# A change to a kernel

A Trainium2 kernel in raw Bass for eight cores. Each change is traced through the code before it is run; then its result is given, and at the end why.

## The inputs

From the reference program:

~~~python
D_MODEL = 1024
BATCH = 1
SEQ = 1024
DEPTH = 1
GMLP_WIDTH = D_MODEL
GMLP_GROUPS = 8
GMLP_GROUP_DIM = GMLP_WIDTH // GMLP_GROUPS
GMLP_CHUNK = 128
HGRN_HEADS = 8
HGRN_DK = 128
HGRN_DV = D_MODEL // HGRN_HEADS
HGRN_KEY_WIDTH = HGRN_HEADS * HGRN_DK
HGRN_VAL_WIDTH = HGRN_HEADS * HGRN_DV
HGRN_CHUNK = 64
HGRN_SCALE = HGRN_DK ** -0.5
N_BRANCHES = 2
D_FF = -(-(8 * D_MODEL) // (3 * 256)) * 256
IN_SIZES = (GMLP_WIDTH, GMLP_WIDTH, HGRN_KEY_WIDTH, HGRN_KEY_WIDTH,
            HGRN_VAL_WIDTH, HGRN_VAL_WIDTH, D_MODEL, D_MODEL)
IN_WIDTH = sum(IN_SIZES)
NORM_EPS = 1e-6
kernel_name = "gmlp_hgrn2_gated_hybrid_block"
_drawn_inputs = setup_inputs
def setup_inputs(seed: int = 0) -> dict:
    key = jax.random.key(seed)
    ks = jax.random.split(key, 16)
    f32 = jnp.float32
    def normal(k, shape, scale):
        return jax.random.normal(k, shape, f32) * scale
    return {
        "x": normal(ks[0], (BATCH, SEQ, D_MODEL), 1.0),
        "norm_mix_g": 1.0 + normal(ks[1], (DEPTH, D_MODEL), 0.05),
        "w_in": normal(ks[2], (DEPTH, D_MODEL, IN_WIDTH), D_MODEL ** -0.5),
        "gmlp_ln_g": 1.0 + normal(ks[3], (DEPTH, GMLP_WIDTH), 0.05),
        "gmlp_ln_b": normal(ks[4], (DEPTH, GMLP_WIDTH), 0.02),
        "gmlp_w_s": normal(ks[5], (DEPTH, GMLP_GROUPS, GMLP_CHUNK, GMLP_CHUNK), GMLP_CHUNK ** -0.5),
        "gmlp_b_s": 1.0 + normal(ks[6], (DEPTH, GMLP_GROUPS, GMLP_CHUNK), 0.1),
        "hgrn_lb_table": normal(ks[7], (DEPTH + 1, HGRN_KEY_WIDTH), 0.5),
        "hgrn_norm_g": 1.0 + normal(ks[8], (DEPTH, HGRN_DV * HGRN_HEADS), 0.05),
        "w_branch_a": normal(ks[9], (DEPTH, GMLP_WIDTH, D_MODEL), GMLP_WIDTH ** -0.5),
        "w_branch_b": normal(ks[10], (DEPTH, HGRN_VAL_WIDTH, D_MODEL), HGRN_VAL_WIDTH ** -0.5),
        "w_out": normal(ks[11], (DEPTH, D_MODEL, D_MODEL), D_MODEL ** -0.5),
        "norm_ffn_g": 1.0 + normal(ks[12], (DEPTH, D_MODEL), 0.05),
        "w_gate_up": normal(ks[13], (DEPTH, D_MODEL, 2 * D_FF), D_MODEL ** -0.5),
        "w_down": normal(ks[14], (DEPTH, D_FF, D_MODEL), D_FF ** -0.5),
        "norm_final_g": 1.0 + normal(ks[15], (D_MODEL,), 0.05),
    }
def setup_inputs(seed=0):
    import zlib
    import numpy as np
    out = dict(_drawn_inputs(seed))
    spreads = {}
    factors = {'gmlp_ln_g': 4.974,
     'gmlp_ln_b': 24.535,
     'hgrn_norm_g': 3.755,
     'gmlp_b_s': 2.959,
     'norm_ffn_g': 2.784}
    for name, (base, spread) in spreads.items():
        noise = np.random.default_rng([zlib.crc32(name.encode()), seed]).standard_normal(out[name].shape)
        drawn = base * np.exp(spread * noise) if base else spread * noise
        out[name] = __import__('jax').numpy.asarray(drawn.astype(out[name].dtype))
    for name, factor in factors.items():
        out[name] = (out[name] * factor).astype(out[name].dtype)
    return out
~~~

## The kernel

This version passes the check below. Parts that the changes do not touch are left out, as marked.

~~~python
from contextlib import ExitStack
import concourse.bass as bass
from concourse import mybir
F32 = mybir.dt.float32
F32R = mybir.dt.float32r
I32 = mybir.dt.int32
ACT = mybir.ActivationFunctionType
ALU = mybir.AluOpType
AX = mybir.AxisListType
P = 128
CORES = 8
T = 1024
OWN = T // CORES
PAST = T - OWN
assert OWN == P
D = 1024
KC = D // P
H = 512
HEADS = 8
NPC = PAST // P
CH = 64
D_FF = -(-(8 * D) // (3 * 256)) * 256
FC = D_FF // P
NGU = -(-D_FF // H)
GU_LAST = D_FF - (NGU - 1) * H
EPS = 1e-6
DK_SCALE = float(P) ** -0.5
HB = HEADS // 2
UNITS = (["F0", "F1"] + [f"F{h}" for h in range(2, HEADS)] + ["V0", "q", "g", "ga", "v", "u", "gb", "V1", "wa", "wb", "wo"]
         + [f"gu{j}" for j in range(NGU)] + ["down"])
OWN_UNITS = ("q", "g", "ga", "v", "u", "gb")
LATE_UNITS = UNITS[UNITS.index("wa"):]
# ... lines 33 to 42 left out
PAIRS = {
# ... lines 44 to 47 left out
def pieces(unit, s):
# ... lines 49 to 54 left out
    return [(s, H * half, H, half) for half in (0, 1)]
def steps_of(unit, first=0, last=None):
    n = KC if unit[0] in "FV" else tiles_of(unit)
    return [(unit, s) for s in range(first, n if last is None else last)]
def woven(own, gates):
    steps = []
    for k in range(KC):
        steps += own[:2] if k == 0 else own[k + 1:k + 2]
        steps.append(gates[k])
    return steps
STEPS = (
# ... lines 66 to 71 left out
def act_steps(j):
    after = UNITS[UNITS.index(f"gu{j}") + 1]
    n = tiles_of(after)
    return [(after, 0), (after, 6), (after, 7)] if n > 7 else [(after, 0), (after, n - 1), ("down", 1)]
def tiles_at(unit, s):
    if unit == "F01":
        return [("F0", 0), ("F1", 0)]
    return [(unit, 0 if unit[0] == "F" else s // 2 if unit[0] == "V" else s)]
TILE, TILE_NAMES = {}, []
FROM_STEP, TO_STEP = [], []
for _i, (_u, _s) in enumerate(STEPS):
    for _name in tiles_at(_u, _s):
        if _name not in TILE:
            TILE[_name] = len(TILE_NAMES)
            TILE_NAMES.append(_name)
            FROM_STEP.append(_i)
            TO_STEP.append(_i)
        TO_STEP[TILE[_name]] = _i
N_TILES = len(TILE_NAMES)
DONE = [0] * N_TILES
for _n, _t in enumerate(sorted(range(N_TILES), key=lambda t: (TO_STEP[t], t))):
    DONE[_t] = _n + 1
def done(unit, last=None):
    return DONE[TILE[unit, tiles_of(unit) - 1 if last is None else last]]
RAW_SLOTS, HI_SLOTS = 6, 4
LATE_SLOTS = 2 * KC
LATE_HI_OF = (1, 2, 1, 2)
LATE_RAW, LATE_HI = {}, {}
for _s, _n in enumerate(LATE_HI_OF):
    LATE_RAW.update({RAW_SLOTS + len(LATE_RAW) + _i: _s for _i in range(4 - _n)})
    LATE_HI.update({HI_SLOTS + len(LATE_HI) + _i: _s for _i in range(_n)})
LOADS = [("x", 0), ("w", 0), ("w", 1)] + [("x", _k) for _k in range(1, KC)] + [("w", _t) for _t in range(2, N_TILES)]
STREAM = ([("x", 0), ("head", 0), ("head", 1), ("x", 1), ("w", 0), ("w", 1)] + [("x", _k) for _k in range(2, KC)]
          + [("w", _t) for _t in range(2, N_TILES)])
def place(wanted, slots, late):
    free_at = {s: (-1, s) for s in range(slots)}
    free_at.update({s: (STEPS.index(("V1", 2 * tile + 1)), s) for s, tile in late.items()})
    before, had, placed = {}, {}, {}
    for load in wanted:
        kind, t = load
        begin, end = (0, t / KC) if kind == "x" else (FROM_STEP[t], TO_STEP[t])
        s = min(free_at, key=lambda s: free_at[s])
        assert free_at[s][0] < max(begin, 1), (load, s)
        had[s] = had.get(s, 0) + 1
        placed[load] = (s, before.get(s), had[s])
        before[s] = load
        free_at[s] = (end, s)
    return placed
RAW_PLACE = place(LOADS, RAW_SLOTS, LATE_RAW)
HI_PLACE = place([load for load in LOADS if load[0] == "w"], HI_SLOTS, LATE_HI)
def raw_slot(t):
    return RAW_PLACE["w", t][0]
def hi_slot(t):
    return HI_PLACE["w", t][0]
EARLY = 3
SPLITS_AT = [[] for _ in STEPS]
_at = 0
for _t in range(EARLY, N_TILES):
    _slot, _before, _ = HI_PLACE["w", _t]
    _free = (TO_STEP[_before[1]] if _before else STEPS.index(("V1", 2 * LATE_HI[_slot] + 1)) if _slot in LATE_HI
             else KC - 1)
    _at = max(_at, _free + 1)
    assert _at <= FROM_STEP[_t]
    SPLITS_AT[_at].append(_t)
READ_ACT = [0, 2, 4, 6, 7]
READ_DVE = [1, 3, 5]
V_MIX, V_LB0, V_LB1, V_FFN, V_BS = range(5)
ROW_LN_G, ROW_LN_B, ROW_HGRN = range(3)
HEAD_COLS = 2 * P
BEHIND = 4
WARM_UP = 14
R_HEADS, R_LN, R_FFN, R_FIN = (0, 2), 1, 3, 4
def build(nc, x_t, x_own, w_stream, vectors, rows, final_row, w_spatial, rms_row, out):
    with ExitStack() as ctx:
        def sb(name, shape, dt=F32):
            return ctx.enter_context(nc.sbuf_tensor(name, shape, dt))
        def overlay(*wanted):
            with ExitStack() as late:
                return [late.enter_context(nc.sbuf_tensor(*w)) for w in wanted]
        def sem(name):
            return ctx.enter_context(nc.semaphore(name))
        vecs = sb("vecs", [P, 5, KC])
# ... lines 154 to 161 left out
        inv_ffn = sb("inv_ffn", [P, 1])
        raw, low = [], []
        for i in range(RAW_SLOTS):
            low += overlay((f"w_lo{i}", [P, D], F32R))
            raw.append(sb(f"raw{i}", [P, D]))
        w_hi = [sb(f"w_hi{i}", [P, D], F32R) for i in range(HI_SLOTS)]
        lie = overlay(*[(f"late_raw{i}", [P, D], F32) for i in range(LATE_SLOTS)])
        lie_r = overlay(*[(f"late_split{i}", [P, D], F32R) for i in range(LATE_SLOTS)])
        h_hi, h_lo = sb("h_hi", [P, KC, T], F32R), sb("h_lo", [P, KC, T], F32R)
        for s in range(KC // 2):
            four = (2 * s, 2 * s + 1, KC + 2 * s, KC + 2 * s + 1)
            raw += [lie[i] for i in four[LATE_HI_OF[s]:]]
            low += [lie_r[i] for i in four[LATE_HI_OF[s]:]]
            w_hi += [lie_r[i] for i in four[:LATE_HI_OF[s]]]
        v_norm, mixed, ln_b, u_gate = overlay(*[(n, [P, D], F32) for n in ("v_norm", "mixed", "ln_b", "u_gate")])
        ln_g = mixed
        x1_hi, x1_lo, silu0, silu1, act0, act1 = overlay(
            ("x1_hi", [P, KC, P], F32R), ("x1_lo", [P, KC, P], F32R),
            ("silu0", [P, H], F32), ("silu1", [P, H], F32), ("act0", [P, H], F32), ("act1", [P, H], F32))
        values = sb("values", [P, KC, H])
        ssq, squares0, squares1 = overlay(("ssq", [P, T], F32), ("squares0", [P, T], F32), ("squares1", [P, T], F32))
        rms_ve, rms_t = squares0, squares1
        m_hi, m_lo, resid = overlay(("m_hi", [P, KC, P], F32R), ("m_lo", [P, KC, P], F32R), ("resid", [P, D], F32))
        k_tok = sb("k_tok", [P, HB, NPC, P])
        act_hi, act_lo = overlay(("act_hi", [P, FC, P], F32R), ("act_lo", [P, FC, P], F32R))
        logf, cum, key, k_mid, q_mid, exp_cum, q_sc, scores, keep, o_tok = (
            sb(n, [P, HB, P]) for n in ("logf", "cum", "key", "k_mid", "q_mid", "exp_cum", "q_sc", "scores", "keep",
                                        "o_tok"))
        k_end, q_cum = sb("k_end", [P, HB, CH]), sb("q_cum", [P, HB, CH])
        o_sq = logf
        (gate_b,) = overlay(("gate_b", [P, D], F32))
        fgt = [sb(f"fgt{i}", [P, T]) for i in range(2)]
        decay = sb("decay", [P, 1 + PAST])
        (ya_gated,) = overlay(("ya_gated", [P, D], F32))
        inv_rms = sb("inv_rms", [P, T])
        (final_g,) = overlay(("final_g", [P, D], F32))
        f_own = sb("f_own", [P, HEADS, P])
        state = sb("state", [P, HB, P])
        qry = sb("qry", [P, HEADS, P])
        s_gate = sb("s_gate", [P, D])
        q_tok = s_gate
        (spatial,) = overlay(("spatial", [P, D], F32))
        a_hi, a_lo = sb("a_hi", [P, KC, P], F32R), sb("a_lo", [P, KC, P], F32R)
        o_hi, o_lo = [None, None], [None, None]
        o_hi[0], o_lo[0] = sb("o_hi0", [P, HB, P], F32R), sb("o_lo0", [P, HB, P], F32R)
        (gate_a,) = overlay(("gate_a", [P, D], F32))
        (hgrn_g,) = overlay(("hgrn_g", [P, D], F32))
        o_hi[1], o_lo[1] = sb("o_hi1", [P, HB, P], F32R), sb("o_lo1", [P, HB, P], F32R)
        warm = sb("warm", [P, 1])
        proj = [ctx.enter_context(nc.psum_tensor(f"proj{i}", [P, 2 * H], F32)) for i in range(2)]
        ps_a = ctx.enter_context(nc.psum_tensor("ps_a", [P, 2 * H], F32))
        ps_b = ctx.enter_context(nc.psum_tensor("ps_b", [P, 2 * H], F32))
        raw_loaded = [sem(f"raw_loaded{i}") for i in range(RAW_SLOTS + len(LATE_RAW))]
        vec_loaded, ln_loaded, late_loaded, out_stored = (
            sem("vec_loaded"), sem("ln_loaded"), sem("late_loaded"), sem("out_stored"))
        w_hi_ready, w_lo_ready, tiles_done = sem("w_hi_ready"), sem("w_lo_ready"), sem("tiles_done")
        head_loaded = [sem("head_loaded0"), sem("head_loaded1")]
        head_hi_ready, head_lo_ready = sem("head_hi_ready"), sem("head_lo_ready")
        const_ready, pool_const, lb_exp, lb_step = sem("const_ready"), sem("pool_const"), sem("lb_exp"), sem("lb_step")
        h_hi_ready, h_lo_ready, sq_ready, ssq_step = (
            sem("h_hi_ready"), sem("h_lo_ready"), sem("sq_ready"), sem("ssq_step"))
        root_step, root_guess = sem("root_step"), sem("root_guess")
        inv_ready, row_done, row_step, row_guess = sem("inv_ready"), sem("row_done"), sem("row_step"), sem("row_guess")
        row_stored, tok_loaded = sem("row_stored"), sem("tok_loaded")
        v_bank_done, v_read_act, v_read_dve = sem("v_bank_done"), sem("v_read_act"), sem("v_read_dve")
        f_copied = sem("f_copied")
        f_scaled, f_sig, f_own_ready, f_ready, decay_ready, k_ready = (
            sem("f_scaled"), sem("f_sig"), sem("f_own_ready"), sem("f_ready"), sem("decay_ready"), sem("k_ready"))
        k_turned, k_tok_ready, ds_done, state_ready = (
            sem("k_turned"), sem("k_tok_ready"), sem("ds_done"), sem("state_ready"))
        own_read = sem("own_read")
        bn_step, ln_step, z_ready, mixed_done, mix_ready, a_ready, a_turned, a_hi_ready, a_lo_ready = (
            sem("bn_step"), sem("ln_step"), sem("z_ready"), sem("mixed_done"), sem("mix_ready"), sem("a_ready"),
            sem("a_turned"), sem("a_hi_ready"), sem("a_lo_ready"))
        s_gate_ready = sem("s_gate_ready")
        q_turned, qry_ready, mask_ready = sem("q_turned"), sem("qry_ready"), sem("mask_ready")
        logf_ready, key_ready, cum_ready, mid_ready, exp_ready = (
            sem("logf_ready"), sem("key_ready"), sem("cum_ready"), sem("mid_ready"), sem("exp_ready"))
# ... lines 240 to 254 left out
        def f32(ap):
            return ap.bitcast(F32)
        def by_head(ap2d):
            return ap2d.rearrange("p (h n) -> p h n", n=P)
        def halved(ap, b):
            return ap[:, H * b:H * b + H]
        def heads_of(b):
            return slice(HB * b, HB * b + HB)
        def v_bank(c):
            return halved([proj[0], ps_a, ps_b, proj[1]][c // 2], c % 2)
        def proj_of(unit):
            if unit in ("F0", "F1"):
                return [ps_b, proj[1]][int(unit[1])]
            if unit[0] == "F":
                return proj[1]
            return proj[LATE_UNITS.index(unit) % 2 if unit in LATE_UNITS else 0]
        def squares_of(k):
            return [squares0, squares1][k % 2]
        def w_lo(t):
            return low[raw_slot(t)]
        def act_bank(j):
            return halved([ps_a, ps_b][j // 2 % 2], j % 2)
        def block_width(j):
            return GU_LAST if j == NGU - 1 else H
        @block.sync
        def _(sp):
            for kind, t in STREAM:
                if kind == "head":
                    sp.dma_start(raw[raw_slot(t)][:, 0:HEAD_COLS], w_stream[t, :, 0:HEAD_COLS]).then_inc(head_loaded[t], 16)
                    continue
                slot, before, _count = RAW_PLACE[kind, t]
                if before and before[0] == "x":
                    sp.wait_ge(sq_ready, before[1] + 1)
                    sp.wait_ge(h_lo_ready, before[1] + 1)
                elif before:
                    sp.wait_ge(tiles_done, DONE[before[1]])
                elif slot in LATE_RAW:
                    sp.wait_ge(tiles_done, done("V1", LATE_RAW[slot]))
                src = x_t[:, t, :] if kind == "x" else w_stream[t]
                cols = slice(HEAD_COLS if kind == "w" and t < 2 else 0, D)
                sp.dma_start(raw[slot][:, cols], src[:, cols]).then_inc(raw_loaded[slot], 16)
            for b in range(2):
                sp.wait_ge([out_ready, out1_ready][b], 1)
                sp.dma_start(halved(out, b), halved(resid, b)).then_inc(out_stored, 16)
            sp.wait_ge(out_stored, 32)
        @block.gpsimd
        def _(pool):
            nc.gpsimd.memset(ones[:], 1.0).then_inc(const_ready, 1)
            nc.gpsimd.memset(zero[:], 0.0).then_inc(const_ready, 1)
            nc.gpsimd.memset(decay[:, 0:1], 1.0).then_inc(const_ready, 1)
            nc.gpsimd.memset(ident[:], 0.0).then_inc(pool_const, 1)
            nc.gpsimd.memset(causal[:], 1.0).then_inc(pool_const, 1)
            pool.wait_ge(pool_const, 2)
            nc.gpsimd.affine_select(out=ident[:], in_=ident[:], compare_op=ALU.not_equal, fill=1.0, base=0,
                                    pattern=[[1, P]], channel_multiplier=-1).then_inc(const_ready, 1)
            nc.gpsimd.affine_select(out=causal[:], in_=causal[:], compare_op=ALU.is_ge, fill=0.0, base=0,
                                    pattern=[[1, P]], channel_multiplier=-1).then_inc(pool_const, 1)
            pool.wait_ge(pool_const, 3)
            nc.gpsimd.memset(causal[0:CH, CH:P], 0.0).then_inc(const_ready, 1)
            nc.gpsimd.memset(keep[:], 1.0).then_inc(pool_const, 1)
            nc.gpsimd.memset(scores[:], 0.0).then_inc(mask_ready, 1)
            pool.wait_ge(pool_const, 4)
            nc.gpsimd.memset(keep[:].rearrange("p h (c t) -> p (h c) t", t=CH)[:, :, 0:1], 0.0).then_inc(mask_ready, 1)
            pool.wait_ge(row_step, 4)
            pool.dma_start(rms_row, inv_rms[0:1, :]).then_inc(row_stored, 16)
            pool.wait_ge(row_stored, 16)
            pool.dma_start(inv_tok[:], rms_row.rearrange("o (c p) -> p (o c)", p=P), allow_slow_non_contiguous=True
                           ).then_inc(tok_loaded, 16)
            pool.dma_start(spatial[:], w_spatial).then_inc(ln_loaded, 16)
            pool.dma_start(hgrn_g[:], rows[ROW_HGRN:ROW_HGRN + 1, :].broadcast_to([P, D])).then_inc(ln_loaded, 16)
            pool.wait_ge(ln_loaded, 32)
            nc.gpsimd.affine_select(out=by_head(spatial[:]), in_=by_head(spatial[:]), compare_op=ALU.is_ge, fill=0.0,
                                    base=0, pattern=[[0, KC], [1, P]], channel_multiplier=-1).then_inc(const_ready, 1)
            pool.wait_ge(own_read, OWN_UNITS.index("g") + 1)
            nc.gpsimd.tensor_tensor(s_gate[:], s_gate[:], hgrn_g[:], ALU.mult).then_inc(s_gate_ready, 1)
            pool.wait_ge(o_done, 1)
            pool.dma_start(ln_g[:], rows[ROW_LN_G:ROW_LN_G + 1, :].broadcast_to([P, D])).then_inc(ln_loaded, 16)
            pool.dma_start(ln_b[:], rows[ROW_LN_B:ROW_LN_B + 1, :].broadcast_to([P, D])).then_inc(ln_loaded, 16)
            pool.wait_ge(ln_loaded, 64)
            pool.wait_ge(ln_step, 1)
            nc.gpsimd.tensor_tensor(v_norm[:], v_norm[:], ln_g[:], ALU.mult).then_inc(ln_step, 1)
            pool.wait_ge(ln_step, 2)
            nc.gpsimd.tensor_tensor(v_norm[:], v_norm[:], ln_b[:], ALU.add).then_inc(z_ready, 1)
            pool.wait_ge(ds_done, 2)
            pool.wait_ge(key_ready, 2)
            pool.wait_ge(logf_ready, 2)
            pool.dma_start(resid[:], x_own).then_inc(late_loaded, 16)
            pool.dma_start(final_g[:], final_row.broadcast_to([P, D])).then_inc(late_loaded, 16)
        @block.scalar
        def _(act):
            def split_hi(t):
                slot, _before, count = RAW_PLACE["w", t]
                act.wait_ge(raw_loaded[slot], 16 * count)
                h, before, _count = HI_PLACE["w", t]
                if before:
                    act.wait_ge(tiles_done, DONE[before[1]])
                elif h in LATE_HI:
                    act.wait_ge(tiles_done, done("V1", LATE_HI[h]))
                hi, src = w_hi[h], raw[slot]
                cols = slice(HEAD_COLS if t < 2 else 0, D)
                nc.scalar.copy(hi[:, cols], src[:, cols]).then_inc(w_hi_ready, 1)
            def split_head(t):
                act.wait_ge(head_loaded[t], 16)
                nc.scalar.copy(w_hi[hi_slot(t)][:, 0:HEAD_COLS], raw[raw_slot(t)][:, 0:HEAD_COLS]).then_inc(head_hi_ready, 1)
            def split_x(k):
                slot, _before, count = RAW_PLACE["x", k]
                act.wait_ge(raw_loaded[slot], 16 * count)
                nc.scalar.activation(h_hi[:, k, :], raw[slot][:], ACT.Copy, scale=vecs[:, V_MIX, k:k + 1]
                                     ).then_inc(h_hi_ready, 1)
            def square_x(k):
                if k >= 3:
                    act.wait_ge(ssq_step, k - 2)
                nc.scalar.activation((squares_of(k) if k else ssq)[:], raw[RAW_PLACE["x", k][0]][:], ACT.Square
                                     ).then_inc(sq_ready, 1)
            def guess(n, out, ve):
                act.wait_ge(root_step, 4 * n + 1)
                nc.scalar.activation(out, ve, ACT.Abs_reciprocal_sqrt).then_inc(root_guess, 1)
            def read_values(half):
# ... lines 373 to 376 left out
                for c in READ_ACT:
                    if c < KC - 1:
                        act.wait_ge(v_bank_done, (KC - 1) * half + c + 1)
                    else:
                        act.wait_ge(tiles_done, done(f"V{half}"))
                    nc.scalar.activation(values[:, c, :], v_bank(c), ACT.Copy, scale=1.0 if c else inv_tok[:, 0:1]
                                         ).then_inc(v_read_act, 1)
            def copy_f(h):
                act.wait_ge(tiles_done, done(f"F{h}"))
                nc.scalar.copy(fgt[h][:], proj_of(f"F{h}")[:]).then_inc(f_copied, 1)
            def sigmoid_f(h):
                act.wait_ge(f_scaled, h + 1)
                nc.scalar.activation(fgt[h % 2][:], fgt[h % 2][:], ACT.Sigmoid).then_inc(f_sig, 1)
            def read_own(unit, out, func, scale):
                act.wait_ge(tiles_done, done(unit))
                act.wait_ge(inv_ready, 1)
                if unit == "ga":
                    act.wait_ge(s_gate_ready, 1)
                elif unit == "v":
                    act.wait_ge(o_done, 1)
                nc.scalar.activation(out, proj_of(unit)[:], func, scale=scale).then_inc(own_read, 1)
            def keep_state(b):
                act.wait_ge(ds_done, b + 1)
                if b:
                    act.wait_ge(o_done, b)
                nc.scalar.copy(state[:], by_head(halved(ps_b, 0))).then_inc(state_ready, 1)
            def log_f(b):
                act.wait_ge(f_own_ready, HB * b + HB)
                nc.scalar.activation(logf[:], f_own[:, heads_of(b), :], ACT.Ln).then_inc(logf_ready, 1)
            def exps(b):
                act.wait_ge(mid_ready, 2 * b + 2)
                if b:
                    act.wait_ge(diag_done, b)
                nc.scalar.activation(k_mid[:], q_mid[:], ACT.Exp, scale=-1.0).then_inc(exp_ready, 1)
                act.wait_ge(exp_ready, 4 * b + 1)
                nc.scalar.activation(q_mid[:], q_mid[:], ACT.Exp).then_inc(exp_ready, 1)
# ... lines 413 to 416 left out
            def copy_cross(b):
                act.wait_ge(cross_done, b + 1)
                act.wait_ge(diag_ready, b + 1)
                nc.scalar.copy(scores[0:CH, :, CH:P],
                               ps_a[0:CH, 0:HB * CH].rearrange("p (h t) -> p h t", t=CH)).then_inc(cross_ready, 1)
            def square_o(b):
                act.wait_ge(o_done, b + 1)
                act.wait_ge(cum_ready, b + 1)
                nc.scalar.activation(o_sq[:], by_head(halved(ps_b, 0)), ACT.Square).then_inc(o_sq_ready, 1)
            def split_turned(out, bank, turned, count, ready):
                act.wait_ge(turned, count)
                nc.scalar.copy(out, by_head(bank)).then_inc(ready, 1)
            def split_x1(b):
                act.wait_ge(x1_turned, b + 1)
                for c in range(4 * b, 4 * b + 4):
                    last = nc.scalar.activation(x1_hi[:, c, :], ps_b[:, P * c:P * c + P], ACT.Copy,
                                                scale=vecs[:, V_FFN, c:c + 1])
                last.then_inc(x1_hi_ready, 1)
            def silu_block(j):
                unit, w = f"gu{j}", block_width(j)
                act.wait_ge(tiles_done, done(unit))
                act.wait_ge(root_step, 4 * R_FFN + 4)
                if j >= 2:
                    act.wait_ge(act_ready, j - 1)
                nc.scalar.activation([silu0, silu1][j % 2][:, 0:w], proj_of(unit)[:, 0:w], ACT.Silu,
                                     scale=inv_ffn[:]).then_inc(silu_ready, 1)
            def split_act(j):
                n = block_width(j) // P
                split_turned(act_hi[:, 4 * j:4 * j + n, :], act_bank(j)[:, 0:n * P], act_turned, j + 1, act_hi_ready)
            act.dma_start(vecs[:], vectors).then_inc(vec_loaded, 16)
            act.wait_ge(const_ready, 2)
            nc.scalar.activation(warm[:], zero[:], ACT.Exp)
            for kind, t in STREAM[:KC + EARLY + 2]:
                if (kind, t) == ("x", 0):
                    act.wait_ge(vec_loaded, 16)
                if kind == "head":
                    split_head(t)
                elif kind == "x":
                    split_x(t)
                    if t:
                        square_x(t - 1)
                else:
                    split_hi(t)
                if (kind, t) == ("x", 1):
                    act.wait_ge(lb_step, 2)
                    nc.scalar.activation(lb_tmp[:, 1:3, :], lb_tmp[:, 1:3, :], ACT.Exp).then_inc(lb_exp, 1)
                if (kind, t) == ("w", 2):
                    square_x(KC - 1)
            own0 = inv_tok[:, 0:1]
            for i, (unit, s) in enumerate(STEPS):
                at = (unit, s)
                if at == ("V0", 0):
                    copy_f(1)
# ... lines 470 to 474 left out
                elif at == ("F2", 6):
                    read_own("q", q_tok[:], ACT.Copy, inv_q[:])
                elif at == ("F3", 6):
                    read_own("g", s_gate[:], ACT.Silu, own0)
# ... lines 479 to 558 left out
            act.wait_ge(x2_gained, 1)
            nc.scalar.activation(halved(resid, 0), halved(resid, 0), ACT.Copy, scale=small_r[:, 0:1]
                                 ).then_inc(out_ready, 1)
        @block.vector
        def _(dve):
            def split_lo(t):
                hi, lo, src = w_hi[hi_slot(t)], w_lo(t), raw[raw_slot(t)]
                rest = slice(HEAD_COLS if t < 2 else 0, D)
                dve.wait_ge(w_hi_ready, t + 1)
                nc.vector.tensor_tensor(lo[:, rest], src[:, rest], f32(hi[:, rest]), ALU.subtract
                                        ).then_inc(w_lo_ready, 1)
            def split_head(t):
                hi, lo, src = (a[:, 0:HEAD_COLS] for a in (w_hi[hi_slot(t)], w_lo(t), raw[raw_slot(t)]))
                dve.wait_ge(head_hi_ready, t + 1)
                nc.vector.tensor_tensor(lo, src, f32(hi), ALU.subtract).then_inc(head_lo_ready, 1)
            def split_x(k):
                dve.wait_ge(h_hi_ready, k + 1)
                nc.vector.scalar_tensor_tensor(out=h_lo[:, k, :], in0=raw[RAW_PLACE["x", k][0]][:],
                                               scalar=vecs[:, V_MIX, k:k + 1], in1=f32(h_hi[:, k, :]),
                                               op0=ALU.mult, op1=ALU.subtract).then_inc(h_lo_ready, 1)
            def add_squares(k):
                dve.wait_ge(sq_ready, k + 1)
                if k > 1:
                    dve.wait_ge(ssq_step, k - 1)
                nc.vector.tensor_tensor(ssq[:], ssq[:], squares_of(k)[:], ALU.add).then_inc(ssq_step, 1)
            def refine(n, r, ve, tmp):
                dve.wait_ge(root_guess, n + 1)
                nc.vector.tensor_tensor(tmp, r, r, ALU.mult).then_inc(root_step, 1)
                dve.wait_ge(root_step, 4 * n + 2)
# ... lines 588 to 593 left out
            def lower_bounds():
                dve.wait_ge(vec_loaded, 16)
                nc.vector.tensor_tensor(lb_tmp[:, 0, :], vecs[:, V_LB0, :], vecs[:, V_LB1, :], ALU.max
                                        ).then_inc(lb_step, 1)
                dve.wait_ge(lb_step, 1)
                nc.vector.tensor_tensor(lb_tmp[:, 1:3, :], vecs[:, V_LB0:V_LB1 + 1, :],
                                        lb_tmp[:, 0:1, :].broadcast_to([P, 2, KC]), ALU.subtract).then_inc(lb_step, 1)
            def lower_bounds_end():
                dve.wait_ge(lb_exp, 1)
# ... lines 603 to 616 left out
            def mean_squares():
                dve.wait_ge(row_done, 1)
                nc.vector.tensor_scalar(rms_ve[:], ps_a[:], 1.0 / D, EPS, ALU.mult, ALU.add).then_inc(row_step, 1)
# ... lines 620 to 628 left out
            def query_scale():
                dve.wait_ge(tok_loaded, 16)
                nc.vector.tensor_scalar(inv_q[:], inv_tok[:, 0:1], DK_SCALE, None, ALU.mult).then_inc(inv_ready, 1)
            def scale_f(h):
                if h < 2:
# ... lines 634 to 666 left out
            def ln_stats():
# ... lines 668 to 672 left out
                dve.wait_ge(bn_step, 3)
                nc.vector.tensor_scalar(small_ve[:, 0:1], mean_var[:, 1:2], EPS, None, ALU.add).then_inc(root_step, 1)
            def ln_apply():
                refine(R_LN, small_r[:, 0:1], small_ve[:, 0:1], small_t[:, 0:1])
                nc.vector.tensor_scalar(v_norm[:], v_norm[:], mean_var[:, 0:1], small_r[:, 0:1],
                                        ALU.subtract, ALU.mult).then_inc(ln_step, 1)
            def add_spatial_bias():
                dve.wait_ge(mixed_done, 1)
                dve.wait_ge(ln_step, 2)
                nc.vector.tensor_tensor(by_head(mixed[:]), by_head(ps_b[:]),
                                        vecs[:, V_BS, :, None].broadcast_to([P, KC, P]), ALU.add).then_inc(mix_ready, 1)
            def gate_u():
                dve.wait_ge(mix_ready, 1)
                dve.wait_ge(own_read, OWN_UNITS.index("u") + 1)
                nc.vector.tensor_tensor(u_gate[:], u_gate[:], mixed[:], ALU.mult).then_inc(a_ready, 1)
            def split_turned(out, bank, hi, hi_ready, count, ready):
                dve.wait_ge(hi_ready, count)
                nc.vector.tensor_tensor(out, by_head(bank), f32(hi), ALU.subtract).then_inc(ready, 1)
            def split_x1(b):
                dve.wait_ge(x1_hi_ready, b + 1)
# ... lines 693 to 697 left out
            def by_chunk(t):
                return t[:].rearrange("p h (c t) -> p (h c) t", t=CH)
            def own_sums(b):
# ... lines 701 to 713 left out
                nc.vector.tensor_tensor(by_chunk(q_mid), by_chunk(cum),
                                        by_chunk(cum)[:, :, CH // 2 - 1:CH // 2].broadcast_to([P, 2 * HB, CH]),
                                        ALU.subtract).then_inc(mid_ready, 1)
                nc.vector.tensor_tensor(k_end[:], cum[:, :, CH - 1:CH].broadcast_to([P, HB, CH]), cum[:, :, 0:CH],
                                        ALU.subtract).then_inc(mid_ready, 1)
            def own_keys(b):
                hs = heads_of(b)
# ... lines 721 to 754 left out
            def head_norm_end(b):
                refine(R_HEADS[b], small_r[:], small_ve[:], small_t[:])
                dve.wait_ge(o_gated, b + 1)
                nc.vector.tensor_tensor(o_tok[:], o_tok[:], small_r[:, :, None].broadcast_to([P, HB, P]), ALU.mult
                                        ).then_inc(o_ready, 1)
            def gate_ya():
                dve.wait_ge(tiles_done, done("wa"))
                dve.wait_ge(own_read, OWN_UNITS.index("ga") + 1)
                nc.vector.tensor_tensor(ya_gated[:], proj_of("wa")[:], gate_a[:], ALU.mult).then_inc(ya_ready, 1)
            def merge(b):
                dve.wait_ge(tiles_done, done("wb") - (0 if b else 3))
# ... lines 766 to 772 left out
            def add_residual(b):
                dve.wait_ge(tiles_done, done("wo") - (0 if b else 3))
                dve.wait_ge(late_loaded, 32)
                nc.vector.tensor_tensor(halved(resid, b), halved(proj_of("wo"), b), halved(resid, b), ALU.add
                                        ).then_inc(x1_ready, 1)
            def row_stats(b, ready, n):
                dve.wait_ge(ready, b + 1)
                nc.vector.bn_stats(stats[:, b, :], halved(resid, b)).then_inc(bn_step, 1)
            def row_mean_square(n):
# ... lines 782 to 786 left out
                dve.wait_ge(ms_ready, n + 1)
                nc.vector.tensor_scalar(small_ve[:, 0:1], small_t[:, 0:1], EPS, None, ALU.add).then_inc(root_step, 1)
            def ffn_norm():
                refine_to = small_r[:, 0:1]
# ... lines 791 to 799 left out
            def hidden(j):
                unit, w = f"gu{j}", block_width(j)
                dve.wait_ge(silu_ready, j + 1)
                if j >= 2:
                    dve.wait_ge(act_turned, j - 1)
                nc.vector.scalar_tensor_tensor(out=[act0, act1][j % 2][:, 0:w], in0=proj_of(unit)[:, H:H + w],
                                               scalar=inv_ffn[:], in1=[silu0, silu1][j % 2][:, 0:w],
                                               op0=ALU.mult, op1=ALU.mult).then_inc(act_ready, 1)
            def split_act(j):
                n = block_width(j) // P
                ks = slice(4 * j, 4 * j + n)
                split_turned(act_lo[:, ks, :], act_bank(j)[:, 0:n * P], act_hi[:, ks, :], act_hi_ready, j + 1,
                             act_lo_ready)
            def add_ffn(b):
                dve.wait_ge(tiles_done, done("down", FC // 2 * (b + 1) - 1))
                nc.vector.tensor_tensor(halved(resid, b), halved(proj_of("down"), b), halved(resid, b), ALU.add
                                        ).then_inc(x2_ready, 1)
            lower_bounds()
            for kind, t in STREAM[:KC + EARLY + 2]:
                if kind == "head":
                    split_head(t)
                elif kind == "x":
                    split_x(t)
                    if 2 <= t < KC - 1:
                        add_squares(t - 1)
                else:
                    split_lo(t)
                if (kind, t) == ("x", 3):
                    lower_bounds_end()
                if (kind, t) == ("w", 2):
                    add_squares(KC - 2)
                    add_squares(KC - 1)
            for i, (unit, s) in enumerate(STEPS):
                at = (unit, s)
                ahead = STEPS[min(i + BEHIND, len(STEPS) - 1)]
                if at == ("V0", 0):
                    mean_squares()
# ... lines 837 to 966 left out
        def _(pe):
            def wait_tile(t):
                pe.wait_ge(w_hi_ready, t + 1)
                pe.wait_ge(w_lo_ready, t + 1)
            def wait_v_read(half, c):
                order = READ_ACT if c in READ_ACT else READ_DVE
                pe.wait_ge(v_read_act if c in READ_ACT else v_read_dve, len(order) * half + order.index(c) + 1)
            def value_step(half, k):
                t = TILE[f"V{half}", k // 2]
                wait_tile(t)
                hi, lo = w_hi[hi_slot(t)], w_lo(t)
                def product(c, k):
                    if k == 0:
                        wait_bank(c)
                    tok, w = slice(P * c, P * c + P), slice(H * (k % 2), H * (k % 2) + H)
                    nc.tensor.matmul(v_bank(c), h_hi[:, k, tok], hi[:, w], start=(k == 0), stop=False)
                    nc.tensor.matmul(v_bank(c), h_hi[:, k, tok], lo[:, w], start=False, stop=False)
                    return nc.tensor.matmul(v_bank(c), h_lo[:, k, tok], hi[:, w], start=False, stop=(k == KC - 1))
                def wait_bank(c):
                    if half and c == 0:
                        pe.wait_ge(own_read, len(OWN_UNITS))
                    elif c == 2:
                        if half:
                            pe.wait_ge(k_tok_ready, 7)
                        else:
                            pe.wait_ge(row_step, 1)
                    elif c == 4:
                        if half:
                            pe.wait_ge(a_lo_ready, 1)
                        else:
                            pe.wait_ge(f_copied, 2)
                    elif c == 6:
                        if half:
                            pe.wait_ge(f_scaled, HEADS)
                        else:
                            pe.wait_ge(f_copied, 1)
                for c in (0, 1, 6, 7, 4, 5, 2, 3) if half == 0 and k == 0 else range(KC):
                    last = product(c, k)
                    if k == KC - 1 and c < KC - 1:
                        last.then_inc(v_bank_done, 1)
                    if half == 0 and k == 0 and c == 6:
                        sum_squares()
                if k % 2:
                    last.then_inc(tiles_done, 1)
            def wait_free(unit):
                after_values = {"q": (0, (0, 1)), "F2": (0, (6, 7)), "wa": (1, (0, 1)), "wb": (1, (6, 7))}
                if unit in after_values:
                    half, chunks = after_values[unit]
                    for c in chunks:
                        wait_v_read(half, c)
                elif unit in OWN_UNITS[1:]:
                    pe.wait_ge(own_read, OWN_UNITS.index(unit))
                elif unit[0] == "F" and unit not in ("F0", "F1"):
                    pe.wait_ge(f_scaled, int(unit[1:]))
                elif unit == "wo":
                    pe.wait_ge(ya_ready, 1)
                elif unit == "gu0":
                    pe.wait_ge(yb_ready, 2)
                elif unit == "gu1":
                    pe.wait_ge(x1_ready, 2)
                elif unit in LATE_UNITS:
                    pe.wait_ge(act_ready, int(LATE_UNITS[LATE_UNITS.index(unit) - 2][2:]) + 1)
            def forget_step(h, k):
                t = TILE[f"F{h}", 0]
                if h < 2 and k == 0:
                    pe.wait_ge(head_hi_ready, h + 1)
                    pe.wait_ge(head_lo_ready, h + 1)
                elif k == (HEAD_COLS // P if h < 2 else 0):
                    wait_tile(t)
                if k == 0:
                    wait_free(f"F{h}")
                if h < 2:
                    pe.wait_ge(h_hi_ready, k + 1)
                    pe.wait_ge(h_lo_ready, k + 1)
                out, ws = proj_of(f"F{h}"), slice(P * k, P * k + P)
                hi, lo = w_hi[hi_slot(t)][:, ws], w_lo(t)[:, ws]
                for b in range(2):
                    nc.tensor.matmul(halved(out, b), hi, halved(h_hi[:, k, :], b), start=(k == 0), stop=False)
                for b in range(2):
                    nc.tensor.matmul(halved(out, b), hi, halved(h_lo[:, k, :], b), start=False, stop=False)
                for b in range(2):
                    last = nc.tensor.matmul(halved(out, b), lo, halved(h_hi[:, k, :], b), start=False,
                                            stop=(k == KC - 1))
                if k == KC - 1:
                    last.then_inc(tiles_done, 1)
            def wait_input(unit, k):
                if unit == "wa" and k == 0:
                    pe.wait_ge(a_hi_ready, 1)
                    pe.wait_ge(a_lo_ready, 1)
                elif unit == "wb" and k % 4 == 0:
                    pe.wait_ge(o_hi_ready, k // 4 + 1)
                    pe.wait_ge(o_lo_ready, k // 4 + 1)
                elif unit == "wo" and k % 4 == 0:
                    pe.wait_ge(m_hi_ready, k // 4 + 1)
                    pe.wait_ge(m_lo_ready, k // 4 + 1)
                elif unit == "gu0" and k % 4 == 0:
                    pe.wait_ge(x1_hi_ready, k // 4 + 1)
                    pe.wait_ge(x1_lo_ready, k // 4 + 1)
                elif unit == "down" and k % 4 == 0:
                    pe.wait_ge(act_hi_ready, k // 4 + 1)
                    pe.wait_ge(act_lo_ready, k // 4 + 1)
            def stationary(unit, k):
                if unit in ("wa", "wb", "wo", "down") or unit[:2] == "gu":
                    if unit == "wb":
                        return o_hi[k // HB][:, k % HB, :], o_lo[k // HB][:, k % HB, :]
                    hi, lo = {"wa": (a_hi, a_lo), "wo": (m_hi, m_lo), "down": (act_hi, act_lo)}.get(unit, (x1_hi, x1_lo))
                    return hi[:, k, :], lo[:, k, :]
                return h_hi[:, k, 0:OWN], h_lo[:, k, 0:OWN]
            def own_tile(unit, s):
                t = TILE[unit, s]
# ... lines 1077 to 1133 left out
            def turn(out, src, count, done):
                for c in range(count):
                    cs = slice(P * c, P * c + P)
                    last = nc.tensor.transpose(out[:, cs], src[:, cs], ident[:])
                last.then_inc(done, 1)
# ... lines 1139 to 1165 left out
            def turn_o(b):
                pe.wait_ge(o_ready, b + 1)
                pe.wait_ge(diag_ready, b + 1)
                turn(halved(ps_b, 1), o_tok[:].rearrange("p h n -> p (h n)"), HB, o_turned)
            def turn_merged(b):
                pe.wait_ge(m_ready, b + 1)
                pe.wait_ge(cross_ready, 2)
                turn(halved(ps_a, b), halved(gate_b, b), 4, m_turned)
            def turn_x1(b):
                pe.wait_ge(x1_ready, b + 1)
                pe.wait_ge(o_gated, 2)
                pe.wait_ge(o_lo_ready, 2)
                turn(halved(ps_b, b), halved(resid, b), 4, x1_turned)
# ... lines 1179 to 1182 left out
                elif j >= 2:
                    pe.wait_ge(x1_lo_ready, 2)
                else:
                    pe.wait_ge(m_lo_ready, 2)
                turn(act_bank(j), [act0, act1][j % 2][:], block_width(j) // P, act_turned)
            pe.wait_ge(const_ready, 1)
            for _ in range(WARM_UP):
                nc.tensor.matmul(ps_a[:, 0:P], ones[:], ones[:], start=True, stop=True)
            for unit, s in STEPS:
                at = (unit, s)
                if unit[0] == "V":
                    value_step(int(unit[1:]), s)
                elif unit[0] == "F":
                    for h in unit[1:]:
                        forget_step(int(h), s)
                else:
                    own_tile(unit, s)
                if at == ("q", 2):
                    turn_keys(0)
                elif at == ("F2", 2):
                    turn_keys(1)
                elif at == ("g", 1):
                    pe.wait_ge(own_read, 1)
                    wait_v_read(0, 4)
                    wait_v_read(0, 5)
# ... lines 1208 to 1252 left out
def kernel(x, norm_mix_g, w_in, gmlp_ln_g, gmlp_ln_b, gmlp_w_s, gmlp_b_s, hgrn_lb_table, hgrn_norm_g,
# ... lines 1254 to 1280 left out
    vectors = [np.asarray(a).reshape(KC, P).T for a in (
        np.asarray(norm_mix_g)[0], np.asarray(hgrn_lb_table)[0], np.asarray(hgrn_lb_table)[1],
        np.asarray(norm_ffn_g)[0], np.asarray(gmlp_b_s)[0])]
# ... lines 1284 to 1300 left out
    args = [nc.dram_tensor(n, in_maps[0][n].shape, F32, kind="ExternalInput").ap() for n in names]
    out = nc.dram_tensor("out", (OWN, D), F32, kind="ExternalOutput").ap()
    rms_row = nc.dram_tensor("rms_row", (1, T), F32, kind="Internal").ap()
# ... lines 1304 to 1307 left out
~~~

## The check

Each version is built for the chip and then run in the instruction-level simulator with its race detector on. The run must end, and the outputs must be finite and agree with the reference within bounds. A version can fail by a data race, a semaphore race, a deadlock, NaN or inf, wrong values, a read of memory that it has not written, or a refusal by the build. The simulator fills memory that was never written with NaN and refuses most reads of bytes that still belong to an earlier tile.

## Change 1, to the kernel above

~~~diff
--- before.py
+++ after.py
@@ -101,14 +101,19 @@
     LATE_RAW.update({RAW_SLOTS + len(LATE_RAW) + _i: _s for _i in range(4 - _n)})
     LATE_HI.update({HI_SLOTS + len(LATE_HI) + _i: _s for _i in range(_n)})
 LOADS = [("x", 0), ("w", 0), ("w", 1)] + [("x", _k) for _k in range(1, KC)] + [("w", _t) for _t in range(2, N_TILES)]
-STREAM = ([("x", 0), ("head", 0), ("head", 1), ("x", 1), ("w", 0), ("w", 1)] + [("x", _k) for _k in range(2, KC)]
-          + [("w", _t) for _t in range(2, N_TILES)])
+X_APART = 4
+X_SLOT = RAW_SLOTS + len(LATE_RAW)
+STREAM = ([("x0", 0), ("head", 0), ("head", 1), ("x0", 1), ("x", 1), ("w", 0), ("w", 1)]
+          + [("x", _k) for _k in range(2, KC)] + [("w", _t) for _t in range(2, N_TILES)])
 def place(wanted, slots, late):
     free_at = {s: (-1, s) for s in range(slots)}
     free_at.update({s: (STEPS.index(("V1", 2 * tile + 1)), s) for s, tile in late.items()})
     before, had, placed = {}, {}, {}
     for load in wanted:
         kind, t = load
+        if kind == "x" and t >= X_APART:
+            placed[load] = (X_SLOT + t - X_APART, None, 1)
+            continue
         begin, end = (0, t / KC) if kind == "x" else (FROM_STEP[t], TO_STEP[t])
         s = min(free_at, key=lambda s: free_at[s])
         assert free_at[s][0] < max(begin, 1), (load, s)
@@ -178,6 +183,7 @@
         x1_hi, x1_lo, silu0, silu1, act0, act1 = overlay(
             ("x1_hi", [P, KC, P], F32R), ("x1_lo", [P, KC, P], F32R),
             ("silu0", [P, H], F32), ("silu1", [P, H], F32), ("act0", [P, H], F32), ("act1", [P, H], F32))
+        raw += overlay(*[(f"x_apart{i}", [P, D], F32) for i in range(KC - X_APART)])
         values = sb("values", [P, KC, H])
         ssq, squares0, squares1 = overlay(("ssq", [P, T], F32), ("squares0", [P, T], F32), ("squares1", [P, T], F32))
         rms_ve, rms_t = squares0, squares1
@@ -211,7 +217,8 @@
         proj = [ctx.enter_context(nc.psum_tensor(f"proj{i}", [P, 2 * H], F32)) for i in range(2)]
         ps_a = ctx.enter_context(nc.psum_tensor("ps_a", [P, 2 * H], F32))
         ps_b = ctx.enter_context(nc.psum_tensor("ps_b", [P, 2 * H], F32))
-        raw_loaded = [sem(f"raw_loaded{i}") for i in range(RAW_SLOTS + len(LATE_RAW))]
+        raw_loaded = [sem(f"raw_loaded{i}") for i in range(X_SLOT + KC - X_APART)]
+        x0_loaded = [sem("x0_loaded0"), sem("x0_loaded1")]
         vec_loaded, ln_loaded, late_loaded, out_stored = (
             sem("vec_loaded"), sem("ln_loaded"), sem("late_loaded"), sem("out_stored"))
         w_hi_ready, w_lo_ready, tiles_done = sem("w_hi_ready"), sem("w_lo_ready"), sem("tiles_done")
@@ -278,14 +285,17 @@
             return GU_LAST if j == NGU - 1 else H
         @block.sync
         def _(sp):
+            sp.dma_start(vecs[:], vectors).then_inc(vec_loaded, 16)
             for kind, t in STREAM:
                 if kind == "head":
-                    sp.dma_start(raw[raw_slot(t)][:, 0:HEAD_COLS], w_stream[t, :, 0:HEAD_COLS]).then_inc(head_loaded[t], 16)
+                    continue
+                if kind == "x0":
+                    sp.dma_start(halved(raw[RAW_PLACE["x", 0][0]], t), halved(x_t[:, 0, :], t)).then_inc(x0_loaded[t], 16)
                     continue
                 slot, before, _count = RAW_PLACE[kind, t]
                 if before and before[0] == "x":
                     sp.wait_ge(sq_ready, before[1] + 1)
-                    sp.wait_ge(h_lo_ready, before[1] + 1)
+                    sp.wait_ge(h_lo_ready, before[1] + 2)
                 elif before:
                     sp.wait_ge(tiles_done, DONE[before[1]])
                 elif slot in LATE_RAW:
@@ -356,6 +366,10 @@
             def split_head(t):
                 act.wait_ge(head_loaded[t], 16)
                 nc.scalar.copy(w_hi[hi_slot(t)][:, 0:HEAD_COLS], raw[raw_slot(t)][:, 0:HEAD_COLS]).then_inc(head_hi_ready, 1)
+            def split_x0(b):
+                act.wait_ge(x0_loaded[b], 16)
+                nc.scalar.activation(halved(h_hi[:, 0, :], b), halved(raw[RAW_PLACE["x", 0][0]], b), ACT.Copy,
+                                     scale=vecs[:, V_MIX, 0:1]).then_inc(h_hi_ready, 1)
             def split_x(k):
                 slot, _before, count = RAW_PLACE["x", k]
                 act.wait_ge(raw_loaded[slot], 16 * count)
@@ -443,18 +457,20 @@
             def split_act(j):
                 n = block_width(j) // P
                 split_turned(act_hi[:, 4 * j:4 * j + n, :], act_bank(j)[:, 0:n * P], act_turned, j + 1, act_hi_ready)
-            act.dma_start(vecs[:], vectors).then_inc(vec_loaded, 16)
+            for t in range(2):
+                act.dma_start(raw[raw_slot(t)][:, 0:HEAD_COLS], w_stream[t, :, 0:HEAD_COLS]).then_inc(head_loaded[t], 16)
             act.wait_ge(const_ready, 2)
             nc.scalar.activation(warm[:], zero[:], ACT.Exp)
-            for kind, t in STREAM[:KC + EARLY + 2]:
-                if (kind, t) == ("x", 0):
+            for kind, t in STREAM[:KC + EARLY + 3]:
+                if (kind, t) == ("x0", 0):
                     act.wait_ge(vec_loaded, 16)
                 if kind == "head":
                     split_head(t)
+                elif kind == "x0":
+                    split_x0(t)
                 elif kind == "x":
                     split_x(t)
-                    if t:
-                        square_x(t - 1)
+                    square_x(t - 1)
                 else:
                     split_hi(t)
                 if (kind, t) == ("x", 1):
@@ -571,8 +587,13 @@
                 hi, lo, src = (a[:, 0:HEAD_COLS] for a in (w_hi[hi_slot(t)], w_lo(t), raw[raw_slot(t)]))
                 dve.wait_ge(head_hi_ready, t + 1)
                 nc.vector.tensor_tensor(lo, src, f32(hi), ALU.subtract).then_inc(head_lo_ready, 1)
+            def split_x0(b):
+                dve.wait_ge(h_hi_ready, b + 1)
+                nc.vector.scalar_tensor_tensor(out=halved(h_lo[:, 0, :], b), in0=halved(raw[RAW_PLACE["x", 0][0]], b),
+                                               scalar=vecs[:, V_MIX, 0:1], in1=f32(halved(h_hi[:, 0, :], b)),
+                                               op0=ALU.mult, op1=ALU.subtract).then_inc(h_lo_ready, 1)
             def split_x(k):
-                dve.wait_ge(h_hi_ready, k + 1)
+                dve.wait_ge(h_hi_ready, k + 2)
                 nc.vector.scalar_tensor_tensor(out=h_lo[:, k, :], in0=raw[RAW_PLACE["x", k][0]][:],
                                                scalar=vecs[:, V_MIX, k:k + 1], in1=f32(h_hi[:, k, :]),
                                                op0=ALU.mult, op1=ALU.subtract).then_inc(h_lo_ready, 1)
@@ -815,9 +836,11 @@
                 nc.vector.tensor_tensor(halved(resid, b), halved(proj_of("down"), b), halved(resid, b), ALU.add
                                         ).then_inc(x2_ready, 1)
             lower_bounds()
-            for kind, t in STREAM[:KC + EARLY + 2]:
+            for kind, t in STREAM[:KC + EARLY + 3]:
                 if kind == "head":
                     split_head(t)
+                elif kind == "x0":
+                    split_x0(t)
                 elif kind == "x":
                     split_x(t)
                     if 2 <= t < KC - 1:
@@ -1028,16 +1051,13 @@
                     pe.wait_ge(act_ready, int(LATE_UNITS[LATE_UNITS.index(unit) - 2][2:]) + 1)
             def forget_step(h, k):
                 t = TILE[f"F{h}", 0]
-                if h < 2 and k == 0:
-                    pe.wait_ge(head_hi_ready, h + 1)
-                    pe.wait_ge(head_lo_ready, h + 1)
-                elif k == (HEAD_COLS // P if h < 2 else 0):
+                if k == (HEAD_COLS // P if h < 2 else 0):
                     wait_tile(t)
                 if k == 0:
                     wait_free(f"F{h}")
                 if h < 2:
-                    pe.wait_ge(h_hi_ready, k + 1)
-                    pe.wait_ge(h_lo_ready, k + 1)
+                    pe.wait_ge(h_hi_ready, k + 2)
+                    pe.wait_ge(h_lo_ready, k + 2)
                 out, ws = proj_of(f"F{h}"), slice(P * k, P * k + P)
                 hi, lo = w_hi[hi_slot(t)][:, ws], w_lo(t)[:, ws]
                 for b in range(2):
@@ -1049,6 +1069,20 @@
                                             stop=(k == KC - 1))
                 if k == KC - 1:
                     last.then_inc(tiles_done, 1)
+            def forget_first():
+                heads = [(h, proj_of(f"F{h}"), w_hi[hi_slot(TILE[f"F{h}", 0])][:, 0:P], w_lo(TILE[f"F{h}", 0])[:, 0:P])
+                         for h in range(2)]
+                for b in range(2):
+                    for h, out, hi, lo in heads:
+                        pe.wait_ge(head_hi_ready, h + 1)
+                        pe.wait_ge(h_hi_ready, b + 1)
+                        nc.tensor.matmul(halved(out, b), hi, halved(h_hi[:, 0, :], b), start=True, stop=False)
+                    for h, out, hi, lo in heads:
+                        pe.wait_ge(head_lo_ready, h + 1)
+                        nc.tensor.matmul(halved(out, b), lo, halved(h_hi[:, 0, :], b), start=False, stop=False)
+                    for h, out, hi, lo in heads:
+                        pe.wait_ge(h_lo_ready, b + 1)
+                        nc.tensor.matmul(halved(out, b), hi, halved(h_lo[:, 0, :], b), start=False, stop=False)
             def wait_input(unit, k):
                 if unit == "wa" and k == 0:
                     pe.wait_ge(a_hi_ready, 1)
@@ -1192,6 +1226,8 @@
                 at = (unit, s)
                 if unit[0] == "V":
                     value_step(int(unit[1:]), s)
+                elif at == ("F01", 0):
+                    forget_first()
                 elif unit[0] == "F":
                     for h in unit[1:]:
                         forget_step(int(h), s)
~~~

### Trace

1. The hunks, in the diff's order.
 - `STREAM` drops `("x", 0)` and gains two `("x0", b)` halves. `X_APART = 4`, `X_SLOT = RAW_SLOTS + len(LATE_RAW)`.
 - `place` sends x 4 to 7 to slots from `X_SLOT`, each with count 1.
 - `raw` gains four `x_apart` tiles, overlaid from the address where `values` begins.
 - `raw_loaded` is lengthened by four; `x0_loaded` has two new semaphores.
 - SP loads `vecs`, skips heads, loads x0 in halves into `x0_loaded`, and its `h_lo_ready` threshold becomes `+ 2`.
 - ACT gains `split_x0`, issues both head DMAs, runs `STREAM[:KC + EARLY + 3]`, and squares x(t-1) unconditionally.
 - DVE gains `split_x0`; `split_x` waits `k + 2`; same longer prefix.
 - PE: `forget_step` loses the k = 0 head waits and its thresholds become `k + 2`; `forget_first` handles `("F01", 0)`.

2. `STREAM` by hand: x0/0, head 0, head 1, x0/1, x 1, w 0, w 1 (7 entries), x 2 to x 7 (13), w 2 (14). The prefix is 8 + 3 + 3 = 14, so it ends with w 2. ACT and DVE agree on it.

3. Do the `raw` indices match? `LATE_HI_OF = (1, 2, 1, 2)` gives 3 + 2 + 3 + 2 = 10 late raw slots. `X_SLOT` is 16 and x 4..7 take 16..19. The list `raw` holds 6, then 10 appended in the `for s` loop, then the four `x_apart` tiles: indices 16..19. `raw_loaded` has 16 + 4 = 20 entries. It fits.

4. Bytes of `x_apart`: four tiles of D * 4 = 4096 bytes per partition, 16 KiB. `values` is KC * H * 4 = 16 KiB and begins at the same address. So the tiles lie exactly under `values` and do not reach `ssq`, `squares0` or `squares1`, which start after it. No space is added.

5. Can `values` be written while x 4..7 are still being read? The readers are ACT (`split_x`, `square_x`) and DVE (`split_x`). The first `values` write by ACT waits `v_bank_done`, whose increment at k = 7 of V0 follows F01 work on PE that needed `h_lo_ready` 9, so DVE's x 7 read is complete. ACT's squares complete before DVE's `add_squares(7)` passes `sq_ready` 8, and that precedes the DVE reads in the stream. For ACT's own write after its own read, `mean_squares` and its row chain stand between. The other overlays there are used later still. No early conflict is visible.

6. New thresholds of `h_hi_ready` and `h_lo_ready`: x0 halves give 1 and 2, x k gives k + 2. `split_x(k)` on DVE waits k + 2; `forget_step` waits k + 2; SP's reuse of x k's slot waits `before[1] + 2`. All consistent. The squaring of x 0 occurs at x 1, after both `x0_loaded` waits on ACT; `sq_ready` still counts k + 1.

7. PE at F01 step 0. For b = 0, h = 0 the waits are `head_hi_ready` 1 and `h_hi_ready` 1, then `start=True` into the first bank of `ps_b`; h = 1 uses `proj[1]`. Four distinct banks each get one `start=True` and then two accumulating products. The removed block carried `head_hi_ready` and `head_lo_ready` waits for k = 0; both are now in `forget_first`, and `wait_free` has no branch that waits for F0 or F1. At k = 1 the head columns 128..255 are already covered, and k = 2 calls `wait_tile`. This holds.

8. Head DMAs on ACT write `raw[1][:, 0:256]` and `raw[2][:, 0:256]`; SP writes the columns from 256 on. The ranges are disjoint and each has its own semaphore. `vecs` is still awaited through `vec_loaded` by ACT and DVE.

9. Now the load counts. `act.wait_ge(raw_loaded[slot], 16 * count)` uses `had[s]` from `place`. `LOADS` still begins with `("x", 0)`. By hand: x 0 takes slot 0 with `had[0]` = 1, w 0 slot 1, w 1 slot 2, x 1 slot 3, x 2 slot 4, x 3 slot 5. The late slots are keyed by V1 step indices, so they are not the minimum. x 4..7 leave through the new `continue`.

10. w 2 is next. Free keys: slot 0 is (0.0, 0), slot 3 is (0.125, 3), slot 4 (0.25, 4), slot 5 (0.375, 5); slots 1 and 2 hold F0 and F1 until the last F01 step. The minimum is slot 0. So `RAW_PLACE["w", 2]` is `(0, ("x", 0), 2)`.

11. Does anything bring `raw_loaded[0]` to 32? The old stream did so with x 0 (16) and later loads. Here x 0 is loaded by `sp.dma_start(halved(raw[...], t), ...).then_inc(x0_loaded[t], 16)`, which leaves `raw_loaded[0]` at 0. The branch that increments `raw_loaded[slot]` is reached for slot 0 first by w 2, giving 16. Heads use `head_loaded`. No printed line adds the missing 16.

12. `split_hi(2)`, the last entry of ACT's prefix, runs `act.wait_ge(raw_loaded[0], 32)` with the value at 16. The next load into slot 0 has `before` = `("w", 2)`, so SP waits `tiles_done` at `DONE[2]`. That needs PE to finish tile 2, and PE's `wait_tile(2)` needs `w_hi_ready` 3, which only ACT's `split_hi(2)` gives. The cycle ACT, SP, PE is closed. DVE also stops in `split_lo(2)`.

13. Does an earlier fault come first? PE can run F01 and nothing beyond tile 2; no race or unwritten read was found in steps 4 to 8 before that point. The omitted lines of `sum_squares`, `scale_f` and the others come after or beside this and are not needed.

14. Weighing: the missing increment holds on every schedule, since placement is computed in Python and the wait is unconditional. The forecast is a deadlock with ACT waiting for `raw_loaded[0]` at 32 while it stays at 16.

Verdict before the run: it deadlocks (chance of passing: 3 in 100).

### Result

The version deadlocked.

~~~text
DeadlockException: Deadlock detected!
simulate(): machine quiescent with 13 timeline(s) still parked — deadlock:
  Core 0: PE waits for ACT, ACT waits for SP, SP waits for PE.
  Core 0: PE is stuck at I-1957 (EventSemaphore, just before kernel.py:1005): w_hi_ready (Sem126) is 2 and must be >= 3. ACT I-465 (TensorCopy, kernel.py:365) would add 1, but ACT is stuck at it; 151 more instructions would add to it.
  Core 0: ACT is stuck at I-465 (TensorCopy, kernel.py:365): raw_loaded0 (Sem100) is 16 and must be >= 32. SP I-81 (DMACopy, kernel.py:305) would add 16, but SP is stuck at it; 15 more instructions would add to it.
  Core 0: SP is stuck at I-81 (DMACopy, kernel.py:305): tiles_done (
~~~

## Trying a fix

Steps 11 and 12 found it: PE's `w_hi_ready` 2 of 3, ACT's `raw_loaded0` 16 of 32, and SP's `tiles_done`, where the message is cut. A repair must keep the load of x 0, counted by `x0_loaded`, out of `had`, for every later tile in that slot.

~~~diff
--- before.py
+++ after.py
@@ -118,5 +118,5 @@
         s = min(free_at, key=lambda s: free_at[s])
         assert free_at[s][0] < max(begin, 1), (load, s)
-        had[s] = had.get(s, 0) + 1
+        had[s] = had.get(s, 0) + (load != ("x", 0))
         placed[load] = (s, before.get(s), had[s])
         before[s] = load
~~~

Tile 2 now gets count 1, so ACT waits for 16, which SP's load gives; later tiles of slot 0 drop by one load too. Slots 1 to 5 and the late slots keep their counts, and placement, space and `before` are unchanged, so SP still waits for both halves of x 0. The main risk is a left-out line that waits on `h_hi_ready` or `h_lo_ready` by old counts, or a hidden conflict of `x_apart` with `values`. Chance of passing: 88 in 100.

The patched version passed the check.

The pass confirms that the wait of `split_hi(2)` is met and that the left-out lines the forecast worried about bring no second fault; the patched version was not run on a chip. The patch cures the fault, adds no order and gives up no part of the change. "A repair must keep the load of x 0 [...] out of `had`" is too strong: one x 0 half could add its 16 to `raw_loaded[0]`, with ACT waiting there for that half.

## Why change 1 failed

The rule comes from the code: a wait's threshold must not exceed the increments that can arrive before it. Before the change, x 0's own load added its 16 to `raw_loaded[0]`, so the count that `place` computed and the increments agreed. A chip would hang too (not run); the Trainium skill's page on debugging hangs names an unsatisfiable semaphore wait as a cause.

The trace in hindsight. The forecast of the trace was right, and steps 9 to 12 decided it.

Step 5's phrase that `add_squares(7)` "precedes the DVE reads in the stream" is ambiguous. It holds for DVE's later reads of the V0 banks, which write `values`, but would be false for its reads of x: DVE calls `add_squares(KC - 1)` at `("w", 2)`, after `split_x(7)` and `split_lo(2)`. The same step closes the reuse under `values` partly on lines of `read_values` and of the row chain after `mean_squares` that are left out. The deadlock does not settle that doubt; the patched version keeps the overlay and passed the check.

Step 13 sets `sum_squares` and `scale_f` aside unseen, which the message bears out for the first failure.

To carry over. When a load is moved to a new semaphore, recount every threshold on the old one, whether Python computes it or it is written out, above all for the next load placed in the same slot.
